# A change to a kernel

A Trainium2 kernel in Tile. Each change is traced through the code before it is run; then its result is given, and at the end why.

## The inputs

From the reference program:

~~~python
D_MODEL = 1024
BATCH = 1
SEQ = 256
DEPTH = 2
N_HEADS = 16
HEAD_DIM = D_MODEL // N_HEADS
D_FF = ((8 * D_MODEL // 3 + 127) // 128) * 128
CONV_WIDTH = 3
CHUNK = 64
Q_BLOCK = 128
N_A_LAYERS = DEPTH // 2
N_B_LAYERS = DEPTH - N_A_LAYERS
RMS_EPS = 1e-6
FORGET_BIAS = 3.0
N_MIXERS = 2
N_ATTN_LAYERS = (DEPTH + 1) // 2
N_REC_LAYERS = DEPTH // 2
HEAD_DIM_2 = 64
N_HEADS_2 = D_MODEL // HEAD_DIM_2
N_KV_HEADS = 2
GROUP = N_HEADS_2 // N_KV_HEADS
ATTN_WIDTH = N_HEADS_2 * HEAD_DIM_2
KV_WIDTH = N_KV_HEADS * HEAD_DIM_2
ATTN_IN = 2 * ATTN_WIDTH + 2 * KV_WIDTH
WINDOW = 128
ATTN_BLOCK = 128
ROPE_THETA = 500000.0
ROPE_DIM = HEAD_DIM_2 // 4
REC_HEADS = 8
REC_KEY_DIM = 128
REC_VALUE_DIM = D_MODEL // REC_HEADS
FORGET_DIM = REC_HEADS * REC_KEY_DIM
REC_WIDTH = REC_HEADS * REC_VALUE_DIM
REC_IN = 2 * FORGET_DIM + 2 * REC_WIDTH
REC_CHUNK = 32
NORM_EPS = 1e-6
_drawn_inputs = setup_inputs
def setup_inputs(seed=0):
    out = dict(first_inputs(seed))
    for name, value in second_inputs(seed + 1).items():
        if name != "x":
            out[name + "_2"] = value
    return out
def setup_inputs(seed=0):
    import zlib
    import numpy as np
    out = dict(_drawn_inputs(seed))
    spreads = {}
    factors = {'pre_norm_w_2': 3.141,
     'post_norm_w_2': 4.831,
     'attn_sinks_2': 5.254,
     'rec_lb_logits_2': 2.802,
     'rec_gnorm_w_2': 27.207,
     'attn_b_out_2': 8.0}
    for name, (base, spread) in spreads.items():
        noise = np.random.default_rng([zlib.crc32(name.encode()), seed]).standard_normal(out[name].shape)
        drawn = base * np.exp(spread * noise) if base else spread * noise
        out[name] = __import__('jax').numpy.asarray(drawn.astype(out[name].dtype))
    for name, factor in factors.items():
        out[name] = (out[name] * factor).astype(out[name].dtype)
    return out
~~~

## The kernel

This version passes the check below. Parts that the changes do not touch are left out, as marked.

~~~python
from contextlib import ExitStack
import numpy as np
import concourse.bass as bass
import concourse.tile as tile
from concourse import mybir
from concourse._compat import with_exitstack
F32 = mybir.dt.float32
F32R = mybir.dt.float32r
BF16 = mybir.dt.bfloat16
U8 = mybir.dt.uint8
I32 = mybir.dt.int32
AF = mybir.ActivationFunctionType
ALU = mybir.AluOpType
AX = mybir.AxisListType
P = 128
T = 256
D = 1024
KC = D // P
H = 16
DH = 64
DFF = 2816
NFF = DFF // P
EPS = 1e-6
NEG = -1.0e30
PCOLS = {}
_off = 0
for _n, _w in (
    ("sb_pre", 8), ("sb_post", 8), ("kv_g", 8), ("fox_pre", 8), ("fox_post", 8),
    ("ffn_pre0", 8), ("ffn_pre1", 8), ("ffn_post0", 8), ("ffn_post1", 8),
    ("pre2_0", 8), ("pre2_1", 8), ("post2_0", 8), ("post2_1", 8), ("b_out", 8),
    ("lg0", 8), ("lg1", 8), ("bq", 8), ("bz", 8), ("bk", 1), ("bv", 1),
    ("gn", 1), ("sinks", 16), ("b_f", 1),
    ("cw0", 4 * 2 * NFF), ("cw1", 4 * 2 * NFF),
):
    PCOLS[_n] = (_off, _w)
    _off += _w
NPAR = _off
LEVELS = (1, 2, 4, 8, 16, 32, 64)
FULL = 3
@with_exitstack
def tile_model(
    ctx: ExitStack, tc, x_t, par, pos, cf, cb, cm,
    w_qkv, w_o, w_kv, w_f, w_fq, w_fo, w_up, w_dn, w_ain, w_aout, w_rin, w_rout,
    out, dbg=None,
):
    nc = tc.nc
    V, S, G, PE = nc.vector, nc.scalar, nc.gpsimd, nc.tensor
    const = ctx.enter_context(tc.tile_pool(name="const", bufs=1))
    wraw = ctx.enter_context(tc.tile_pool(name="wraw", bufs=3))
    wspl = ctx.enter_context(tc.tile_pool(name="wspl", bufs=7))
    big = ctx.enter_context(tc.tile_pool(name="big", bufs=2))
    tmp = ctx.enter_context(tc.tile_pool(name="tmp", bufs=2))
    psum = ctx.enter_context(tc.tile_pool(name="psum", bufs=6, space=bass.MemoryType.PSUM))
    def bank(shape=(P, 2, T)):
        return psum.tile(list(shape), F32, tag="b", name="bank")
    def act_set(dt, name):
        return big.tile([P, KC, T], dt, tag="set", name=name, bufs=6)
    def t2(name, shape=(P, 2, T), dt=F32):
        return tmp.tile(list(shape), dt, tag="t2", name=name, bufs=16)
    hx = big.tile([P, KC, T], F32, tag="h", name="hx", bufs=2)
    pt = const.tile([P, NPAR], F32, name="pt")
    cft = const.tile([P, 4 * P + 2], F32, name="cft")
    cbt = const.tile([P, 9 * P + H], BF16, name="cbt")
    cmt = const.tile([P, FULL + 2, P], U8, name="cmt")
    rc, rs, rcq, rsq = [const.tile([P, T], F32, name=n) for n in ("rc", "rs", "rcq", "rsq")]
    wfh = const.tile([P, KC, H], F32R, name="wfh")
    wfl = const.tile([P, KC, H], F32R, name="wfl")
    mhalf = const.tile([P, 1], F32, name="mhalf")
    warm = const.tile([P, T], BF16, name="warm")
    negtri_r = const.tile([P, P], F32R, name="negtri_r")
    NP0 = 160
    def first_loads():
        nc.scalar.dma_start(pt[:, 0:NP0], par[:, 0:NP0])
        raws = feed.start()
        for q in range(4):
            nc.sync.dma_start(hx[:, 2 * q:2 * q + 2], x_t[:, 2 * q:2 * q + 2])
            for i in range(2):
                c = slice(q * 512, q * 512 + 512)
                (nc.scalar if q == 0 and i == 0 else nc.sync).dma_start(raws[i][:, c], srcs[i][:, c])
        V.memset(mhalf, -0.5)
        V.memset(warm, 1.0)
    def more_loads():
        nc.sync.dma_start(cft, cf)
        feed.load()
        nc.sync.dma_start(pt[:, NP0:], par[:, NP0:])
        stage = act_set(F32, "stage").rearrange("p c t -> p (c t)")
        nc.sync.dma_start(stage[:, 0:9 * P + H], cb)
        stage2 = act_set(F32, "stage2").rearrange("p c t -> p (c t)")
        nm = (FULL + 2) * P
        nc.sync.dma_start(stage2[:, 0:nm], cm)
        wf = stage2[:, nm:nm + P]
        nc.sync.dma_start(wf, w_f)
        nc.sync.dma_start(rcq.bitcast(I32), pos)
        def casts():
            V.tensor_copy(cbt, stage[:, 0:9 * P + H])
            V.tensor_copy(negtri_r, negtri)
        def later():
            V.tensor_copy(cmt.rearrange("p a b -> p (a b)"), stage2[:, 0:nm])
            split2(wf.rearrange("p (k c) -> p k c", k=KC), wfh, wfl)
        return casts, later
    ident = cft[:, 0:P]
    ones_d = cft[:, P:2 * P]
    negtri = cft[:, 2 * P:3 * P]
    negone = cft[:, 3 * P:4 * P]
    invf = cft[:, 4 * P:4 * P + 1]
    rsgn = cft[:, 4 * P + 1:4 * P + 2]
    identb = cbt[:, 0:P]
    m_strict = cbt[:, P:2 * P]
    m_causal = cbt[:, 2 * P:3 * P]
    m_gqa = cbt[:, 3 * P:6 * P]
    m_fox = cbt[:, 6 * P:9 * P]
    sel = cbt[:, 9 * P:9 * P + H]
    def pc(name, i=0, n=1):
        o, w = PCOLS[name]
        return pt[:, o + i:o + i + n]
    NH = 7
    NR = 3
    POOL_EVERY = 2
    srcs = []
    for g in range(4):
        srcs += [w_qkv[3 * g + i] for i in range(3)]
    srcs += [w_o[i] for i in range(4)]
    def ffn_srcs(layer):
        r, d = [], 0
        for j in range(NFF):
            r.append(w_up[layer, j])
            if j >= 5 and j % 2 == 1:
                r.append(w_dn[layer, d])
                d += 1
        r += [w_dn[layer, i] for i in range(d, NFF // 2)]
        return r
    srcs += ffn_srcs(0)
    for g in range(4):
        srcs += {0: [w_kv[i] for i in range(4)] + [w_fq[0]], 1: [w_fq[1]]}.get(g, [w_kv[2 * g], w_fq[g], w_kv[2 * g + 1]])
    srcs += [w_fo[i] for i in range(4)]
    srcs += ffn_srcs(1)
    srcs += [w_ain[i] for i in (0, 1, 5, 2, 6, 3, 7, 4, 8)]
    srcs += [w_aout[i] for i in range(4)]
    RIN = ("F0", "U0", "V0", "F1", "U1", "Z0", "V1", "F2", "U2", "Z1", "F3", "U3", "V2", "Z2", "V3", "Z3")
    srcs += [w_rin[4 * int(n[1]) + "FUVZ".index(n[0])] for n in RIN]
    srcs += [w_rout[i] for i in range(4)]
    NG = len(srcs)
    class Feed:
        def __init__(self):
            self.raw, self.hi, self.lo = {}, {}, {}
            self.loaded = 0
            self.pieces = 0
            self.split = 0
            self.pool = 0
            self.taken = 0
            self.done = set()
            self.late = None
        def load(self):
            while self.loaded < NG and self.loaded < self.split // 2 + NR and self.late is None:
                i = self.loaded
                self.raw[i] = wraw.tile([P, 2048], F32, tag="raw", name="raw")
                nc.sync.dma_start(self.raw[i], srcs[i])
                self.loaded += 1
        def start(self):
            for i in range(2):
                self.raw[i] = wraw.tile([P, 2048], F32, tag="raw", name="raw")
            self.loaded, self.pieces = 2, 4
            for p in range(4):
                self.hi[p] = wspl.tile([P, 1024], F32R, tag="whi", name="whi")
                self.lo[p] = wspl.tile([P, 1024], F32R, tag="wlo", name="wlo")
            return [self.raw[i] for i in range(2)]
        def quarter(self, q):
            for i in range(2):
                p, c = 2 * i + q // 2, slice(q % 2 * 512, q % 2 * 512 + 512)
                raw = self.raw[i][:, q * 512:q * 512 + 512]
                S.copy(self.hi[p][:, c], raw)
                V.tensor_tensor(self.lo[p][:, c], raw, self.hi[p][:, c].bitcast(F32), op=ALU.subtract)
            self.split = q + 1
        def flush(self):
            if self.late is not None:
                p, raw = self.late
                V.tensor_tensor(self.lo[p], raw, self.hi[p].bitcast(F32), op=ALU.subtract)
                self.late = None
        def pump(self, n=1):
            for _ in range(n):
# ... lines 181 to 186 left out
                self.hi[p] = wspl.tile([P, 1024], F32R, tag="whi", name="whi")
                self.lo[p] = wspl.tile([P, 1024], F32R, tag="wlo", name="wlo")
                raw = self.raw[i][:, half * 1024:half * 1024 + 1024]
                S.copy(self.hi[p], raw)
                if self.pool > 0 and p % POOL_EVERY == POOL_EVERY - 1:
                    G.tensor_tensor(self.lo[p], raw, self.hi[p].bitcast(F32), op=ALU.subtract)
                else:
                    self.late = (p, raw)
                self.pieces += 1
                self.split = self.pieces
        def need(self, p):
            while self.pieces <= p:
                q = self.pieces
                self.pump()
                assert self.pieces > q
            if self.late is not None and self.late[0] == p:
                self.flush()
    feed = Feed()
    class Gran:
        def __init__(self, k):
            self.i = feed.taken
            self.k = k // 2
            feed.taken += 1
            self.t = {}
        def get(self, k):
            half, kk = divmod(k, self.k)
            p = 2 * self.i + half
            if p not in self.t:
                feed.need(p)
                self.t[p] = [x[p].rearrange("p (k c) -> p k c", k=self.k) for x in (feed.hi, feed.lo)]
            return [x[:, kk] for x in self.t[p]]
        def end(self, half):
            feed.done.add(2 * self.i + half)
    class Lazy:
        def __init__(self, f):
            self.f, self.v = f, None
        def __call__(self):
            if self.v is None:
                self.v = self.f()
            return self.v
    def mm3(o, wh, wl, ah, al, first, last, tok=False, part=None):
        ps = [(wh, ah), (wl, ah), (wh, al)]
        for i in {None: (0, 1, 2), 0: (0, 1), 1: (2,)}[part]:
            w, x_ = ps[i][::-1] if tok else ps[i]
            PE.matmul(o, w, x_, start=(first and i == 0), stop=(last and i == 2), skip_group_check=True)
    def cols_unit(gr, bk, a, j, k, tok, part=None):
        def f():
# ... lines 234 to 244 left out
    def cols(a, tok=False, then=None):
        gr, bk = Gran(KC), Lazy(bank)
        us = [cols_unit(gr, bk, a, j, k, tok) for k in range(KC) for j in range(2)]
        if then is not None:
            us.append(lambda: then(bk()))
        return us
    def cols_outer(a, toks):
        gs = [(Gran(KC), Lazy(bank)) for _ in toks]
        per = [[cols_unit(gr, bk, a, j, k, tok, part) for part in range(2)
                for (gr, bk), tok in zip(gs, toks) for j in range(2)] for k in range(KC)]
        return per, [bk for _, bk in gs]
    def rows_unit(gr, acc, kk, c, act, first, last):
        def f():
            wh, wl = gr.get(kk)
            ah, al = act
            cs = slice(c * P, (c + 1) * P)
            mm3(acc()[c // 2][:, c % 2], wh[:, cs], wl[:, cs], ah, al, first and c % 2 == 0, last)
            if c == KC - 1:
                gr.end(kk)
        return f
    def rows(acc, acts, first=False):
        gr = Gran(2)
        return [rows_unit(gr, acc, kk, c, acts[kk], first and kk == 0, False)
                for kk in range(2) for c in range(KC)]
    def rows_last(acc, acts):
        gr = Gran(2)
        return [[rows_unit(gr, acc, kk, c, acts[kk], False, kk == 1) for kk in range(2)]
                for c in range(KC)]
# ... lines 273 to 281 left out
    cnt = [0]
    def run(units, slots=(), pool=0):
        n, m, done = len(units), len(slots), 0
        for i, u in enumerate(units):
            while done < m and done * n <= i * m:
                for f in slots[done]:
                    f()
                done += 1
            u()
            cnt[0] += 1
            feed.pool = pool - i
            if cnt[0] % 4 == 0:
                feed.pump()
        feed.pool = 0
        for sl in slots[done:]:
            for f in sl:
                f()
    def pipeline(items, stride, offs, start=lambda i: 0):
        m = len(items) - 1
        slots = [[] for _ in range(start(m) + m * stride + offs[max(len(st) for st in items) - 1] + 1)]
        for i, st in enumerate(items):
            for s, f in enumerate(st):
                slots[start(i) + i * stride + offs[s]].append(f)
        return slots
    def place(slots, n, unit, stages, step=1):
        at = -(-(unit + 1) * len(slots) // n)
        for i, f in enumerate(stages):
            slots[at + i * step].append(f)
    LOGEXP = "natural_log_exp_and_others"
    WARM = (11, 14)
    def keep_warm(n):
        b = bank((P, T))
        for _ in range(n):
            PE.matmul(b, warm[:, 0:P], warm, start=True, stop=True, skip_group_check=True)
    class SumSq:
        def __init__(self):
            self.run, self.tail, self.b = None, [], None
        def add(self, src, bias=0.0, tail=False):
            sq = tmp.tile([P, T], F32, tag="sq", name="sq", bufs=5)
# ... lines 321 to 325 left out
            else:
                nr = tmp.tile([P, T], F32, tag="sqr", name="sqr", bufs=2)
                G.tensor_tensor(nr, self.run, sq, op=ALU.add)
                self.run = nr
        def join(self):
            x, y = self.tail
            V.tensor_tensor(x, x, y, op=ALU.add)
            self.tail = [x]
        def cols(self, last):
            first = self.b is None
            xs = [self.run] if first else []
            if first:
                self.b = bank((P, 2, P))
            if last:
                xs += self.tail
            for i, x_ in enumerate(xs):
                for t in range(2):
                    PE.matmul(self.b[:, t], x_[:, t * P:(t + 1) * P], ones_d, start=(first and i == 0 and t == 0),
                              stop=(last and i == len(xs) - 1), skip_group_check=True)
    def rms_of(b, n, scale=1.0):
        r = tmp.tile([P, n], F32, tag="rcol", name="rcol", bufs=4)
        V.tensor_scalar(r, b[:, :, 0], scale, EPS, op0=ALU.mult, op1=ALU.add)
        G.tensor_tensor(r, r, mhalf.to_broadcast([P, n]), op=ALU.pow)
        return r
    def rms_rows(r):
        n = r.shape[1]
        b = bank((P, n * P))
        for i in range(n):
            PE.matmul(b[:, i * P:(i + 1) * P], r[:, i:i + 1].to_broadcast([P, P]), ident, start=(i == 0), stop=True, skip_group_check=True)
        return b
    def enter(chunk, gains, toks, table=None, before=None):
        sets = [(act_set(F32R, "ah"), act_set(F32R, "al")) for _ in gains]
        per, bks = cols_outer(sets[0], toks)
        ssq = SumSq()
        hs = []
        def split_hi(s, c):
            S.activation(sets[s][0][:, c], hs[c], AF.Copy, scale=pc(gains[s], c))
        def split_lo(s, c):
            ah, al = sets[s]
            V.scalar_tensor_tensor(al[:, c], hs[c], pc(gains[s], c), ah[:, c].bitcast(F32),
                                   op0=ALU.mult, op1=ALU.subtract)
        def products(c):
            for u in per[c]:
                u()
                cnt[0] += 1
        for c in range(KC + 1):
            if c < KC:
                if before is not None and c % 2 == 0:
                    before(c // 2)
                hs.append(chunk(c))
                split_hi(0, c)
            if c > 0:
                split_lo(0, c - 1)
                ssq.add(hs[c - 1])
                products(c - 1)
        rstd = tmp.tile([P, T], F32, tag="rstd", name="rstd", bufs=2)
        rcol = Lazy(lambda: rms_of(ssq.b, 2))
        box = {}
        def inv():
            rcol()
            if table is not None:
                S.preload_act_table_set(table)
        def rows_mm():
            box[0] = rms_rows(rcol())
        sl = [[], [lambda: ssq.cols(True)], [inv], [], [rows_mm], [lambda: V.tensor_copy(rstd, box[0])]]
        for s in range(1, len(gains)):
            sl += [[lambda c=c: split_hi(s, c), lambda c=c: split_lo(s, c)] for c in range(KC)]
        return sets, rstd, rcol, [b() for b in bks], sl
    def leave(h, acc, last_units, g, bias=None, last=False):
        ssq = SumSq()
        hn = big.tile([P, KC, T], F32, tag="h", name="hn", bufs=2)
        for i, c in enumerate((0, 2, 4, 6, 1, 3, 5, 7)):
            for u in last_units[c]:
                u()
            y = acc()[c // 2][:, c % 2]
            ssq.add(y, 0.0 if bias is None else pc(bias, c), i > 4)
            if bias is None:
                V.tensor_scalar(hn[:, c], y, pc(g, c), None, op0=ALU.mult)
            else:
                V.tensor_scalar(hn[:, c], y, pc(bias, c), pc(g, c), op0=ALU.add, op1=ALU.mult)
            if i == KC - 2:
                ssq.join()
        ssq.cols(False)
        keep_warm(2)
        ssq.cols(True)
        r = rms_of(ssq.b, 2)
        feed.pump(2)
        keep_warm(WARM[0])
        rb = rms_rows(r)
        if last:
            rs_ = tmp.tile([P, T], F32, tag="rstd", name="rb", bufs=2)
            S.copy(rs_, rb)
            for E, c, n in ((V, 0, 2), (G, 2, 1), (V, 3, 2), (G, 5, 1), (V, 6, 1), (V, 7, 1)):
                c = slice(c, c + n)
                t = t2("rt", (P, n, T))
                rr = (rs_ if E is G else rb).rearrange("p (o t) -> p o t", o=1).to_broadcast([P, n, T])
                E.tensor_tensor(t, hn[:, c], rr, op=ALU.mult)
                E.tensor_tensor(t, t, h[:, c], op=ALU.add)
                (nc.scalar if E is G else nc.sync).dma_start(out[:, c], t)
            return
        keep_warm(WARM[1])
        def chunk(c):
            t = tmp.tile([P, T], F32, tag="rt", name="rt", bufs=2)
            V.tensor_tensor(t, hn[:, c], rb, op=ALU.mult)
            V.tensor_tensor(hn[:, c], t, h[:, c], op=ALU.add)
            return hn[:, c]
        return hn, chunk
    def bc2(r):
        return r.rearrange("p (o t) -> p o t", o=1).to_broadcast([P, 2, T])
    def split2(src, hi, lo):
        S.copy(hi, src)
        V.tensor_tensor(lo, src, hi.bitcast(F32), op=ALU.subtract)
    def split_stages(src, hi, lo):
        return [lambda: S.copy(hi, src()),
                lambda: V.tensor_tensor(lo, src(), hi.bitcast(F32), op=ALU.subtract)]
    def acc_banks():
        return [bank() for _ in range(4)]
    dbgs = [0]
    def debug(h):
        if dbg is not None:
            nc.sync.dma_start(dbg[dbgs[0]], h)
            dbgs[0] += 1
# ... lines 448 to 450 left out
    MAGIC = 1.5 * 2.0 ** 23
    def rope_angles():
        ang, n = t2("ang", (P, T)), t2("rn", (P, T))
        def s0():
            V.tensor_copy(ang, rcq.bitcast(I32))
            V.tensor_scalar(ang, ang, invf, None, op0=ALU.mult)
            V.tensor_scalar(n, ang, float(1 / (2 * np.pi)), MAGIC, op0=ALU.mult, op1=ALU.add)
        def s1():
            V.tensor_scalar(n, n, MAGIC, None, op0=ALU.subtract)
            V.scalar_tensor_tensor(rs, n, -TWO_PI_1, ang, op0=ALU.mult, op1=ALU.add)
            V.scalar_tensor_tensor(rs, n, -TWO_PI_2, rs, op0=ALU.mult, op1=ALU.add)
        def s2():
            V.scalar_tensor_tensor(rs, n, -TWO_PI_3, rs, op0=ALU.mult, op1=ALU.add)
            V.tensor_scalar(rs, rs, 3.1415925, -3.1415925, op0=ALU.min, op1=ALU.max)
        def s3():
            S.activation(rc, rs, AF.Abs)
        def s4():
            V.tensor_scalar(rc, rc, -1.0, float(np.pi / 2), op0=ALU.mult, op1=ALU.add)
        return [s0, s1, s2, s3, s4]
    def rope_sines():
        S.preload_act_table_set("trig_and_small")
        S.activation(rs, rs, AF.Sin)
        S.activation(rc, rc, AF.Sin)
    def rope_tables():
        V.tensor_scalar(rs, rs, rsgn, None, op0=ALU.mult)
        V.tensor_scalar(rcq, rc, 0.125, None, op0=ALU.mult)
        V.tensor_scalar(rsq, rs, 0.125, None, op0=ALU.mult)
    lbA = const.tile([P, KC], F32, name="lbA")
    lbC = const.tile([P, KC], F32, name="lbC")
    lbD = const.tile([P, KC], F32, name="lbD")
    def lower_bounds():
        w = tmp.tile([P, 8, KC], F32, tag="lb", name="lb", bufs=1)
        l0, l1 = pc("lg0", 0, 8), pc("lg1", 0, 8)
        def s0():
            V.tensor_tensor(w[:, 0], l0, l1, op=ALU.max)
            V.tensor_tensor(w[:, 1], l0, w[:, 0], op=ALU.subtract)
            V.tensor_tensor(w[:, 2], l1, w[:, 0], op=ALU.subtract)
        def s1():
            S.activation(w[:, 1:3], w[:, 1:3], AF.Exp)
        def s2():
            V.tensor_tensor(w[:, 3], w[:, 1], w[:, 2], op=ALU.add)
            V.reciprocal(w[:, 3], w[:, 3])
        def s3():
            V.tensor_tensor(w[:, 1], w[:, 1], w[:, 3], op=ALU.mult)
            V.tensor_tensor(w[:, 2], w[:, 2], w[:, 3], op=ALU.mult)
        def s4():
            V.tensor_tensor(w[:, 4], w[:, 1], w[:, 2], op=ALU.add)
            V.tensor_tensor(w[:, 4], w[:, 4], w[:, 1], op=ALU.subtract)
        def s5():
            V.tensor_scalar(w[:, 5], w[:, 4], -1.0, 1.0, op0=ALU.mult, op1=ALU.add)
        def s6():
            for src, dst in ((w[:, 4], lbA), (w[:, 5], lbC)):
                V.tensor_scalar(dst, src, 2.0 ** -60, None, op0=ALU.max)
                V.tensor_scalar(src, src, 2.0 ** -60, NEG, op0=ALU.is_lt, op1=ALU.mult)
        def s7():
            for dst in (lbA, lbC):
                S.activation(dst, dst, AF.Ln)
        def s8():
            for src, dst in ((w[:, 4], lbA), (w[:, 5], lbC)):
                V.tensor_tensor(dst, dst, src, op=ALU.add)
        def s9():
            V.tensor_tensor(lbD, lbA, lbC, op=ALU.subtract)
        return [s0, s1, s2, s3, s4, s5, s6, s7, s8, s9]
    def pv(heads):
        b = bank((P, T))
        for s in range(2):
            for i, (v, w) in enumerate(heads):
                PE.matmul(b[64 * i:64 * i + 64, s * P:T], v(s), w()[:, s * T:(s + 1) * T - s * P], start=(s == 0),
                          stop=(s == 1), skip_group_check=True)
        return b
    LO = G
    STICK = (5, (0, 1, 3, 4, 5, 7, 8, 10, 11, 12))
    def stick(h, chunk):
        (a,), rstd, rcol, (bq, bk), sl = enter(chunk, ["sb_pre"], [False, False], LOGEXP, feed.quarter)
        oh, ol = act_set(F32R, "oh"), act_set(F32R, "ol")
        Q, K, W, OB, pair = {}, {}, {}, {}, {}
        def ev_q(g, b):
            Q[g] = t2("q")
            V.scalar_tensor_tensor(Q[g], b, 0.125, bc2(rstd), op0=ALU.mult, op1=ALU.mult)
        def ev_k(g, b):
            K[g] = t2("k")
            V.tensor_tensor(K[g], b, bc2(rstd), op=ALU.mult)
        def ev_v(g, b):
            W[g] = t2("v")
            for tt in range(2):
                S.activation(W[g][:, tt], b[:, tt], AF.Copy, scale=rcol()[:, tt:tt + 1])
        n = T + P
        def head(g, c, hh):
            o = 64 * hh
            st = {}
            def z_mm():
                ks, qs = K[g][o:o + 64, c], Q[g][o:o + 64, c]
                z = st["z"] = bank((P, 512))
                PE.matmul(z[:, 0:T], ks[:, 0:P], qs, start=True, stop=False, skip_group_check=True)
                PE.matmul(z[:, T:n], ks[:, P:T], qs[:, P:T], start=False, stop=False, skip_group_check=True)
                PE.matmul(z[:, 0:P], identb, m_strict, start=False, stop=False, skip_group_check=True)
                PE.matmul(z[:, T:n], identb, m_strict, start=False, stop=True, skip_group_check=True)
            def softplus():
                e = st["e"] = t2("e", (P, n))
                S.activation(e, st["z"][:, :n], AF.Abs)
                S.activation(e, e, AF.Exp, scale=-1.0)
                S.activation(e, e, AF.Ln, bias=1.0)
            def softplus2():
                sp = st["sp"] = t2("sp", (P, n))
                V.scalar_tensor_tensor(sp, st["z"][:, :n], 0.0, st["e"], op0=ALU.max, op1=ALU.add)
            def split_hi():
                st["hi"] = t2("sph", (P, n), F32R)
                S.copy(st["hi"], st["sp"])
            def split_lo():
                st["lo"] = t2("spl", (P, n), F32R)
                LO.tensor_tensor(st["lo"], st["sp"], st["hi"].bitcast(F32), op=ALU.subtract)
            def later_mm():
                z, sp = st["z"], st["sp"]
                PE.matmul(z[:, P:T], negone, sp[:, T:n], start=False, stop=False, skip_group_check=True)
                PE.matmul(z[:, 0:n], negtri_r, st["hi"], start=False, stop=False, skip_group_check=True)
                PE.matmul(z[:, 0:n], negtri_r, st["lo"], start=False, stop=True, skip_group_check=True)
            def weights():
                at = st["at"] = t2("at", (P, n))
                S.activation(at, st["z"][:, :n], AF.Exp)
            pair.setdefault((g, c), []).append((lambda s: W[g][:, s, c * P + o:c * P + o + 64], lambda: st["at"]))
            def pv_mm():
                OB[g, c] = pv(pair[g, c])
            r = [z_mm, softplus, softplus2, split_hi, split_lo, later_mm, weights]
            return r + ([pv_mm] + split_stages(lambda: OB[g, c], oh[:, 2 * g + c], ol[:, 2 * g + c]) if hh else [])
        run(cols(a, True, lambda b: ev_v(0, b)), sl + [[lambda: ev_q(0, bq)], [lambda: ev_k(0, bk)], [casts], []])
        acc = Lazy(acc_banks)
        kcs = [(oh[:, c], ol[:, c]) for c in range(KC)]
        us = []
        for g in range(1, 4):
            us += (cols(a, False, lambda b, g=g: ev_q(g, b)) + cols(a, False, lambda b, g=g: ev_k(g, b))
                   + cols(a, True, lambda b, g=g: ev_v(g, b)))
        for i in range(3):
            us += rows(acc, kcs[2 * i:2 * i + 2], i == 0)
        heads = [head(g, c, hh) for g in range(4) for c in range(2) for hh in range(2)]
        slots = pipeline(heads, *STICK)
        slots[20].append(later)
        for i, f in enumerate(lower_bounds() + rope_angles()):
            slots[28 + i].append(f)
        slots[-1].append(rope_sines)
        run(us, slots, len(us) - 16)
        return leave(h, acc, rows_last(acc, kcs[6:8]), "sb_post")
    def ffn(h, chunk, layer, side=()):
        (a,), rstd, _, bs, sl = enter(chunk, [f"ffn_pre{layer}"], [False, False], "gelu_apprx_tanh_and_others")
        cw = f"cw{layer}"
        acts = {}
        def conv(b, j):
            u, cv, ge, gu = t2("u"), t2("cv"), t2("ge", (P, T)), t2("gu", (P, T))
            if j % 4 == 0:
                acts["t"] = act_set(F32R, "hl")
            hi, lo = [acts["t"][:, 2 * (j % 4) + i] for i in range(2)]
            acts[j] = (hi, lo)
            def tap(s, t):
                i = 4 * (2 * j + s)
                n = 2 - t
                V.scalar_tensor_tensor(cv[:, s, n:T], u[:, s, 0:T - n], pc(cw, i + t), cv[:, s, n:T],
                                       op0=ALU.mult, op1=ALU.add)
            def s0():
                V.tensor_tensor(u, b, bc2(rstd), op=ALU.mult)
            def s1():
                for s in range(2):
                    i = 4 * (2 * j + s)
                    S.activation(cv[:, s], u[:, s], AF.Identity, scale=pc(cw, i + 2), bias=pc(cw, i + 3))
            def s2():
                tap(0, 1)
                tap(0, 0)
            def s3():
                S.activation(ge, cv[:, 0], AF.Gelu_apprx_tanh)
                tap(1, 1)
                tap(1, 0)
            def s4():
                V.tensor_tensor(gu, ge, cv[:, 1], op=ALU.mult)
            def s5():
                S.copy(hi, gu)
            def s6():
                V.tensor_tensor(lo, gu, hi.bitcast(F32), op=ALU.subtract)
            pend.extend([s0, s1, s2, s3, s4, s5, s6])
        pend = []
        def go(us):
            sl = [[f] for f in pend]
            pend.clear()
            run(us, sl, len(us) if j < NFF - 1 else 0)
        conv(bs[0], 0)
        conv(bs[1], 1)
        first = list(pend)
        pend[:] = [f for x in sl for f in x] + [f for x in zip(first[:7], first[7:]) for f in x]
        acc = Lazy(acc_banks)
        d = 0
        for j in range(2, NFF):
            if j == 12:
                pend.extend(side)
            go(cols(a, False, lambda b: conv(b, j)))
            if j % 2 == 1 and j >= 5:
                go(rows(acc, [acts[2 * d], acts[2 * d + 1]], d == 0))
                d += 1
# ... lines 645 to 648 left out
    def soft_pair(mask, zf, sinks, vs_of, done):
        st = {}
        w = [tmp.tile([P, 2, 2], F32, tag=f"nm{i}", name="nm", bufs=3) if i in (0, 1, 3) or sinks is not None else None
             for i in range(4)]
        n = T + P
        def z_mm():
            z = st["z"] = psum.tile([P, 2, 512], F32, tag="zz", name="zz", bufs=1)
            for i in range(2):
                PE.matmul(z[:, i, 0:n], identb, mask, start=True, stop=False, skip_group_check=True)
            fs = [zf(i) for i in range(2)]
            for j in range(len(fs[0])):
                for i in range(2):
                    c, x, y = fs[i][j]
                    PE.matmul(z[:, i, c], x, y, start=False, stop=(j == len(fs[0]) - 1), skip_group_check=True)
        def row_max():
            z = st["z"]
            neg = sinks is None
            V.reduce_max(w[0][:, 0], z[:, :, 0:P], axis=AX.X, negate=neg)
            V.reduce_max(w[0][:, 1], z[:, :, P:n], axis=AX.X, negate=neg)
            if not neg:
                nb = sinks[2].rearrange("p (o h) -> p o h", o=1).to_broadcast([P, 2, 2])
                V.scalar_tensor_tensor(w[0], w[0], -1.0, nb, op0=ALU.mult, op1=ALU.min)
        def exps(i):
            z = st["z"]
            p = st["p", i] = t2("p", (P, n))
            if sinks is not None:
                S.activation(w[2][:, :, i], w[0][:, :, i], AF.Exp, bias=sinks[i])
            for t, c in enumerate((slice(0, P), slice(P, n))):
                S.activation(p[:, c], z[:, i, c], AF.Exp, bias=w[0][:, t, i:i + 1], accum_out=w[1][:, t, i:i + 1])
        def norm():
            if sinks is not None:
                V.tensor_tensor(w[1], w[1], w[2], op=ALU.add)
            V.reciprocal(w[3], w[1])
            for i in range(2):
                p = st["p", i]
                V.tensor_scalar(p[:, 0:P], p[:, 0:P], w[3][:, 0, i:i + 1], None, op0=ALU.mult)
                V.tensor_scalar(p[:, P:], p[:, P:], w[3][:, 1, i:i + 1], None, op0=ALU.mult)
        def tr(i):
            p = st["p", i]
            tb = st["tb", i] = bank((P, 3, P))
            for j in range(3):
                PE.transpose(tb[:, j], p[:, j * P:(j + 1) * P], ident)
        def tr2(i):
            st["pT", i] = t2("pT", (P, T + P))
            S.copy(st["pT", i].rearrange("p (j t) -> p j t", j=3), st["tb", i])
        def pv_mm():
            done(pv([(lambda s, i=i: vs_of(i, s), lambda i=i: st["pT", i]) for i in range(2)]))
        return [z_mm, row_max, lambda: exps(0), lambda: exps(1), norm,
                lambda: tr(0), lambda: tr2(0), lambda: tr(1), lambda: tr2(1), pv_mm]
    FOX = (10, (0, 2, 4, 6, 8, 11, 12, 13, 14, 16, 17, 18))
    def fox(h, chunk):
# ... lines 700 to 702 left out
        def ev_q(g, b):
            Q[g] = t2("q")
            V.scalar_tensor_tensor(Q[g], b, 0.125, bc2(rstd), op0=ALU.mult, op1=ALU.mult)
        def ev_k(g, b):
            K[g] = t2("k")
            V.tensor_tensor(K[g], b, bc2(rstd), op=ALU.mult)
        def ev_v(g, b):
            W[g] = t2("v")
            for tt in range(2):
                S.activation(W[g][:, tt], b[:, tt], AF.Copy, scale=rcol()[:, tt:tt + 1])
# ... lines 713 to 715 left out
        g3 = tmp.tile([P, T], BF16, tag="g3", name="g3", bufs=1)
        xf, ef, one = t2("xf", (P, T)), t2("ef", (P, T)), t2("one", (P, T))
        def gate0():
            V.tensor_tensor(xf[:H], bf[:H], rstd[:H], op=ALU.mult)
            V.tensor_scalar(xf[:H], xf[:H], pc("b_f")[:H], -1.0, op0=ALU.add, op1=ALU.mult)
            V.memset(one[:H], 1.0)
            V.memset(g3, 0.0)
        def gate1():
            S.activation(ef[:H], xf[:H], AF.Abs)
            S.activation(ef[:H], ef[:H], AF.Exp, scale=-1.0)
            S.activation(ef[:H], ef[:H], AF.Ln, bias=1.0)
        def gate2():
            V.scalar_tensor_tensor(ef[:H], xf[:H], 0.0, ef[:H], op0=ALU.max, op1=ALU.add)
            V.tensor_tensor_scan(xf[:H], one[:H], ef[:H], 0.0, op0=ALU.mult, op1=ALU.add)
        def gate3():
            V.tensor_copy(g3[0:H], xf[:H])
            V.tensor_copy(ef[:H], g3[0:H])
            V.tensor_tensor(xf[:H], xf[:H], ef[:H], op=ALU.subtract)
        def gate4():
            V.tensor_copy(g3[32:32 + H], xf[:H])
            V.tensor_copy(ef[:H], g3[32:32 + H])
            V.tensor_tensor(xf[:H], xf[:H], ef[:H], op=ALU.subtract)
            V.tensor_copy(g3[64:64 + H], xf[:H])
        def heads(g, c):
            def zf(i):
                o, hd = 64 * i, 4 * g + 2 * c + i
                ks, qs = K[g][o:o + 64, c], Q[g][o:o + 64, c]
                sl = sel[0:96, hd:hd + 1].to_broadcast([96, P])
                c0, c1 = slice(0, P), slice(P, T + P)
                return [(c0, sl, g3[0:96, 0:P]), (c1, sl, g3[0:96, :]), (c0, qs[:, 0:P], ks[:, 0:P]), (c1, qs[:, P:T], ks)]
            def vs_of(i, s_):
                return W[g][:, s_, c * P + 64 * i:c * P + 64 * i + 64]
            return soft_pair(m_fox, zf, None, vs_of, lambda b: OB.__setitem__((g, c), b)) + split_stages(
                lambda: OB[g, c], oh[:, 2 * g + c], ol[:, 2 * g + c])
# ... lines 750 to 761 left out
        for i in range(3):
            us += rows(acc, kcs[2 * i:2 * i + 2], i == 0)
        run(us, pipeline([heads(g, c) for g in range(4) for c in range(2)], *FOX), len(us) - 16)
        return leave(h, acc, rows_last(acc, kcs[6:8]), "fox_post")
    SHUF = [((i + 8) % 16 if i < 16 else i) for i in range(32)]
    def silu_stages(dst, u, name, last=V):
        e = t2(name)
        return [lambda: S.activation(e, u, AF.Abs), lambda: S.activation(e, e, AF.Exp, scale=-1.0),
                lambda: S.activation(e, e, AF.Ln, bias=1.0), lambda: V.scalar_tensor_tensor(e, u, 0.0, e, op0=ALU.min, op1=ALU.subtract),
                lambda: S.activation(e, e, AF.Exp), lambda: last.tensor_tensor(dst, u, e, op=ALU.mult)]
    GQ = (7, (0, 1, 3, 4, 6, 8, 9, 10, 11, 12, 13, 14, 15), 10)
    def gqa(h, chunk):
# ... lines 774 to 776 left out
        kv = tmp.tile([P, 2, T], F32, tag="st0", name="kv", bufs=1)
        krv = tmp.tile([P, 2, T], F32, tag="st1", name="krv", bufs=1)
        nsink = tmp.tile([P, H], F32, tag="nsink", name="nsink", bufs=1)
# ... lines 780 to 783 left out
        def ev_kv(b):
            V.tensor_tensor(kv, b, bc2(rstd), op=ALU.mult)
            V.tensor_scalar(kv[:, 0], kv[:, 0], pc("bk"), None, op0=ALU.add)
            V.tensor_scalar(kv[:, 1], kv[:, 1], pc("bv"), None, op0=ALU.add)
        def rot_k():
            ksh = t2("ksh", (P, T))
            V.stream_shuffle(ksh, kv[:, 0], SHUF)
            V.tensor_tensor(ksh, ksh, rs, op=ALU.mult)
            V.tensor_tensor(kr, kv[:, 0], rc, op=ALU.mult)
            V.tensor_tensor(kr, kr, ksh, op=ALU.add)
        def tr_v():
            vb = bank((P, 2, P))
            for tt in range(2):
                PE.transpose(vb[:, tt], kv[:, 1, tt * P:(tt + 1) * P], ident)
            V.tensor_copy(vt, vb)
        def ev_z(g, b):
            u = t2("zu")
            f = silu_stages(zs[:, 2 * g:2 * g + 2], u, "ze", G)
            def bias():
                for c in range(2):
                    V.tensor_scalar(u[:, c], u[:, c], pc("bz", 2 * g + c), None, op0=ALU.add)
            silu[g] = [lambda: V.tensor_tensor(u, b, bc2(rstd), op=ALU.mult), bias] + f
        def ev_q(g, b):
            q, qs_ = t2("q"), t2("qsh")
            Q[g] = q
            def bias():
                for c in range(2):
                    V.tensor_scalar(q[:, c], q[:, c], pc("bq", 2 * g + c), None, op0=ALU.add)
            def rot():
                V.tensor_tensor(qs_, qs_, bc2(rsq), op=ALU.mult)
                V.tensor_tensor(q, q, bc2(rcq), op=ALU.mult)
            rope[g] = [lambda: V.tensor_tensor(q, b, bc2(rstd), op=ALU.mult), bias,
                       lambda: V.stream_shuffle(qs_, q, SHUF), rot,
                       lambda: V.tensor_tensor(q, q, qs_, op=ALU.add), lambda: ready.add(g)]
        def heads(g, c):
            j = 2 * g + c
            y = {}
            def zf(i):
                assert g in ready
                q, o = Q[g], 64 * i
                return [(slice(0, P), q[o:o + 64, c, 0:P], kr[o:o + 64, 0:P]), (slice(P, T + P), q[o:o + 64, c, P:T], kr[o:o + 64, :])]
            def gated():
                y[0] = t2("y", (P, T))
                V.tensor_tensor(y[0], OB[j], zs[:, j], op=ALU.mult)
            sinks = [pc("sinks", 8 * i + j) for i in range(2)] + [nsink[:, 2 * j:2 * j + 2]]
            return soft_pair(m_gqa, zf, sinks, lambda i, s_: vt[:, s_, 64 * i:64 * i + 64], lambda b: OB.__setitem__(j, b)) + [
                gated] + split_stages(lambda: y[0], oh[:, j], ol[:, j])
        def q_of(g):
            return [lambda k=k: rope[g][k]() for k in range(6)]
        def z_of(g):
            return [lambda k=k: silu[g][k]() for k in range(8)]
        ev_q(0, bq)
        run(cols(a, False, lambda b: ev_z(0, b)), sl + [[lambda: ev_kv(bkv)], [rope[0][0]], [rope[0][1]], [rot_k]], 99)
        us, ends = [], []
        for g in range(1, 4):
            us += cols(a, False, lambda b, g=g: ev_q(g, b))
            ends.append((len(us) - 1, q_of(g)))
            us += cols(a, False, lambda b, g=g: ev_z(g, b))
            ends.append((len(us) - 1, z_of(g)))
        acc = Lazy(acc_banks)
        kcs = [(oh[:, c], ol[:, c]) for c in range(KC)]
        for i in range(3):
            us += rows(acc, kcs[2 * i:2 * i + 2], i == 0)
        slots = pipeline([heads(g, c) for g in range(4) for c in range(2)], GQ[0], GQ[1], lambda i: GQ[2])
        place(slots, len(us), 0, [tr_v] + q_of(0)[2:])
        place(slots, len(us), 1, z_of(0))
        for unit, stages in ends:
            place(slots, len(us), unit, stages)
        run(us, slots, len(us) - 16)
        return leave(h, acc, rows_last(acc, kcs[6:8]), "post2_0", bias="b_out")
    REC = (6, (1, 5, 10, 13), (3, 6, 9, 13, 16, 18, 20, 22, 24), (24, 82, 138, 192))
    def hgrn(h, chunk):
        sts = []
        for i in range(2):
            st = tmp.tile([P, 2, 3, P], F32, tag=f"st{i}", name=f"st{i}", bufs=1)
            G.memset(st, 0.0)
            sts.append(st)
        (a,), rstd, rcol, (bf, bq), sl = enter(chunk, ["pre2_1"], [False, False])
        oh, ol = act_set(F32R, "oh"), act_set(F32R, "ol")
        F, U, W, ZU, ready = {}, {}, {}, {}, set()
        def ev(d, g, b):
            if g not in d:
                d[g] = t2("ev")
            V.tensor_tensor(d[g], b, bc2(rstd), op=ALU.mult)
        def ev_v(g, b):
            W[g] = t2("v")
            for tt in range(2):
                S.activation(W[g][:, tt], b[:, tt], AF.Copy, scale=rcol()[:, tt:tt + 1])
            ready.add(("v", g))
        states = [act_set(F32, "state") for _ in range(2)]
        def rec(g):
            st = sts[g % 2]
            X = {}
            kk, pp, rr, q = [states[g % 2][:, 2 * i:2 * i + 2] for i in range(4)]
            def gates():
                l, ls = t2("l"), t2("ls")
                def g1():
                    V.scalar_tensor_tensor(ls, F[g], 0.0, l, op0=ALU.min, op1=ALU.subtract)
                    V.tensor_tensor(F[g], ls, F[g], op=ALU.subtract)
                def g2():
                    G.memset(rr, 0.0)
                    for c in range(2):
                        i = 2 * g + c
                        S.activation(l[:, c], ls[:, c], AF.Abs, scale=-1.0, bias=lbD[:, i:i + 1])
                        V.tensor_scalar(pp[:, c], ls[:, c], lbC[:, i:i + 1], lbA[:, i:i + 1], op0=ALU.add, op1=ALU.max)
                def g3():
                    for c in range(2):
                        i = 2 * g + c
                        S.activation(kk[:, c], F[g][:, c], AF.Exp, bias=lbC[:, i:i + 1])
                return [lambda: S.activation(l, F[g], AF.Abs), lambda: S.activation(l, l, AF.Exp, scale=-1.0),
                        lambda: S.activation(l, l, AF.Ln, bias=1.0), g1, g2,
                        lambda: S.activation(l, l, AF.Exp, scale=-1.0), lambda: S.activation(l, l, AF.Ln, bias=1.0),
                        g3, lambda: G.tensor_tensor(pp, pp, l, op=ALU.add), lambda: ready.add(("k", g))]
            def query():
                return silu_stages(q, U[g], "qe", G) + [lambda: ready.add(("q", g))]
            def scores(lhs, rhs):
                b = bank((P, 2, 2, P))
                for c in range(2):
                    for tt in range(2):
                        s_ = slice(tt * P, (tt + 1) * P)
                        PE.matmul(b[:, c, tt], lhs[:, c, s_], rhs[:, c, s_], start=(c == 0 and tt == 0), stop=True, skip_group_check=True)
                return b
            def select(b, mask):
                mk = cmt[:, mask].rearrange("p (o t) -> p o t", o=1).to_broadcast([P, 2, P])
                for c in range(2):
                    V.copy_predicated(st[:, c, 0:3:2], mk, b[:, c])
            def diag_mm():
                assert ("k", g) in ready and ("q", g) in ready
                X["b", -1] = scores(kk, q)
            def views(li):
                m = (LEVELS + (P,))[li]
                def halves(t_):
                    r_ = t_.rearrange("p c (b two m) -> p (c b) two m", two=2, m=m)
                    return r_[:, :, 0], r_[:, :, 1]
                return m, halves
# ... lines 919 to 943 left out
            def lev_mm(li):
                def f():
# ... lines 946 to 948 left out
                    elif li < len(LEVELS):
                        m, b = LEVELS[li], X["b", FULL]
                        for c in range(2):
                            for tt in range(2):
                                for s_ in range(0, P, 2 * m):
                                    t = tt * P + s_
                                    PE.matmul(b[s_:s_ + m, c, tt, s_ + m:s_ + 2 * m], qk[:, c, t:t + m], qk[:, c, t + m:t + 2 * m],
                                              start=True, stop=True, skip_group_check=True)
                    else:
                        b = X["b", li] = bank((P, 2, P))
                        for c in range(2):
                            PE.matmul(b[:, c], qk[:, c, 0:P], qk[:, c, P:T], start=(c == 0), stop=True, skip_group_check=True)
                return f
            def lev_sel(li):
                def f():
                    if li < FULL:
                        select(X["b", li], li if li >= 0 else FULL + 1)
                    elif li == len(LEVELS) - 1:
                        select(X["b", FULL], FULL)
                    elif li == len(LEVELS):
                        S.copy(st[:, :, 1], X["b", li])
                return f
            def out_mm():
                ob = X["ob"] = bank()
                v = W[g]
                assert ("v", g) in ready
                for c in range(2):
                    vs = slice(c * P, (c + 1) * P)
                    PE.matmul(ob[:, c], v[:, 0, vs], st[:, c, 0:2].rearrange("p a t -> p (a t)"), start=(c == 0), stop=False, skip_group_check=True)
                    PE.matmul(ob[:, c, P:T], v[:, 1, vs], st[:, c, 2], start=False, stop=True, skip_group_check=True)
            def out_sq():
                X["sq"] = t2("osq")
                S.activation(X["sq"], X["ob"], AF.Square)
            def out_rms():
                sq = X["sq"]
                b = bank((P, 4, 2))
                for i in range(4):
                    PE.matmul(b[:, i], sq[:, i // 2, (i % 2) * P:(i % 2 + 1) * P], ones_d[:, 0:2], start=(i == 0), stop=True, skip_group_check=True)
                X["rc"] = rms_of(b, 4, float(D // P))
            def out_row():
                X["rb"] = rms_rows(X["rc"])
            def out_row2():
                X["rn"] = t2("orn")
                S.copy(X["rn"].rearrange("p c t -> p (c t)"), X["rb"])
            def out_norm():
                y = X["y"] = t2("y")
                V.scalar_tensor_tensor(y, X["ob"], pc("gn"), X["rn"], op0=ALU.mult, op1=ALU.mult)
            def out_gate():
                assert ("z", g) in ready
                G.tensor_tensor(X["y"], X["y"], ZU[g], op=ALU.mult)
            c = slice(2 * g, 2 * g + 2)
            body = {0: [diag_mm], 3: [lev_sel(-1)]}
            def at(k, f):
                body.setdefault(k, []).append(f)
            nl = len(LEVELS) + 1
            for i in range(nl):
                for k, f in zip(REC[1], (lev_exp, lev_mul, lev_mm, lev_sel)):
                    at(REC[0] * i + k, f(i))
            end = REC[0] * (nl - 1) + REC[1][-1]
            for k, f in zip(REC[2], [out_mm, out_sq, out_rms, out_row, out_row2, out_norm, out_gate]
                            + split_stages(lambda: X["y"], oh[:, c], ol[:, c])):
                at(end + k, f)
# ... lines 1011 to 1013 left out
        def ev_z(g, b):
            u, ZU[g] = t2("zu"), t2("zs")
            return [lambda: V.tensor_tensor(u, b, bc2(rstd), op=ALU.mult)] + silu_stages(ZU[g], u, "ze", G) + [
                lambda: ready.add(("z", g))]
# ... lines 1018 to 1036 left out
        n = len(us)
        slots = [[] for _ in range(n)]
        for g in range(4):
            for k, fs in recs[g][2].items():
                slots[min(REC[3][g] + k, n - 1)] += fs
        def start(at, f, step):
            def go():
                for i, x in enumerate(f()):
                    slots[at + i * step].append(x)
            slots[at].insert(0, go)
        for at, f, step in late:
            start(at, f, step)
        run(us, slots, 16)
        leave(h, acc, rows_last(acc, kcs[6:8]), "post2_1", last=True)
    with tc.manual_schedule():
# ... lines 1052 to 1059 left out
def _vec(a):
    return a.reshape(8, P).T
def _cols(w, order):
    k = w.shape[0] // P
    w = np.concatenate([w[:, s:s + n] for s, n in order], axis=1)
    g = w.shape[1] // 256
    return np.ascontiguousarray(w.reshape(k, P, g, 256).transpose(2, 1, 0, 3)).reshape(g, P, k * 256)
def _rows(w):
    g = w.shape[0] // 256
    return np.ascontiguousarray(w.reshape(g, 2, P, 1024).transpose(0, 2, 1, 3)).reshape(g, P, 2048)
# ... lines 1070 to 1084 left out
    after = np.where(i[None, :] > i[:, None], 0.0, NEG)
# ... lines 1086 to 1096 left out
def _arrays(x, sb_pre_g, sb_w_qkv, sb_w_o, sb_post_g, kv_norm_g, w_kvf, b_f, fox_pre_g, fox_w_q,
# ... lines 1098 to 1101 left out
    def put(name, a):
        o, w = PCOLS[name]
        par[:a.shape[0], o:o + w] = a
# ... lines 1105 to 1126 left out
    up = [(c * DFF + j * P, P) for j in range(NFF) for c in range(2)]
    heads = [(b + DH * (8 * s + j), DH) for b in (0, 1280) for j in range(8) for s in range(2)]
    ain = [(1024, 256)] + heads
    rin = [(c * 1024 + g * 256, 256) for g in range(4) for c in (1, 0, 2, 3)]
    wao = attn_w_out_2[0].reshape(2, 8, DH, D).transpose(1, 0, 2, 3).reshape(D, D)
# ... lines 1132 to 1146 left out
_OUTS = [((P, KC, T), "float32")]
def kernel(**inputs):
# ... lines 1149 to 1153 left out
    for name, a in host.items():
        arrays[f"in_{name}_dram"] = a
        args.append(nc.dram_tensor(f"in_{name}_dram", a.shape, mybir.dt.from_np(a.dtype), kind="ExternalInput").ap())
    for i, (shape, dtype) in enumerate(_OUTS):
        dt = mybir.dt.from_np(np.dtype(dtype))
        args.append(nc.dram_tensor(f"out_{i}_dram", shape, dt, kind="ExternalOutput").ap())
# ... lines 1160 to 1165 left out
~~~

## The check

Each version is built for the chip and then run in the instruction-level simulator with its race detector on. The run must end, and the outputs must be finite and agree with the reference within bounds. A version can fail by a data race, a semaphore race, a deadlock, NaN or inf, wrong values, a read of memory that it has not written, or a refusal by the build. The simulator fills memory that was never written with NaN and refuses most reads of bytes that still belong to an earlier tile. Tile gives a tile its slot at its first write; tiles of one tag take their slots in the order in which the code first writes them, while other ready work may be reordered; a deadlock over slots is found when the kernel is built. The race detector takes semaphore waits and drains, with what follows from them, as order. Queue order serves between TensorE's matmuls and transposes, except in the row-tile case below; on another engine it does not order a compute instruction's write after an earlier compute instruction's read, whatever the distance. It also counts as data races, when nothing orders them, two engines on one PSUM bank and 32-partition quadrant, reads included; two matmuls from different row tiles of one tiling mode into one bank and quadrant; and two Pool instructions in which different Q7 cores both read or both write the same 16 partitions, the cores being counted from each operand's start partition. A wait on an engine's compute instruction covers its earlier compute instructions. Most reads of SBUF or PSUM bytes last written under another tensor's name are refused, padding included.

## Change 1, to the kernel above

~~~diff
--- before.py
+++ after.py
@@ -519,7 +519,7 @@
                           stop=(s == 1), skip_group_check=True)
         return b
     LO = G
-    STICK = (5, (0, 1, 3, 4, 5, 7, 8, 10, 11, 12))
+    STICK = (5, (0, 1, 3, 4, 5, 8, 9, 11, 12, 13))
     def stick(h, chunk):
         (a,), rstd, rcol, (bq, bk), sl = enter(chunk, ["sb_pre"], [False, False], LOGEXP, feed.quarter)
         oh, ol = act_set(F32R, "oh"), act_set(F32R, "ol")
~~~

### Trace

1. The diff has one hunk. `STICK` keeps stride 5. Offsets for `later_mm`, `weights`, `pv_mm` and the two `split_stages` go from 7, 8, 10, 11, 12 to 8, 9, 11, 12, 13. The first five stages stay at 0, 1, 3, 4, 5. The moved stages touch PSUM tag "b" (`z`, the `pv` bank), tag "t2" (`sph`, `spl`, `sp`, `at`), and the `oh`/`ol` sets.

2. Slot count. `pipeline` gives 15*5 + 13 + 1 = 89 slots, where it gave 88. Units: nine `cols` of 16+1 make 153, and three `rows` of 16 make 48, so n = 201. `run` issues slot s before the first unit i with i*89 >= s*201.

3. Are Q, K and W filled in before a head uses them? Head 4 starts at slot 20, before unit 46; `ev_k(1)` is unit 33. Head 8 starts at slot 40, before unit 91; `ev_k(2)` is unit 84. Head 12 starts at slot 60, before unit 136; `ev_k(3)` is unit 135. This is tight, but the key exists. W[3] is written at unit 152, and the first `pv_mm` of g=3 is slot 65+11 = 76, before unit 172. Closed.

4. Do `rows` units read `oh`/`ol` after they are written? Chunk 5 is finished by head 11 at slot 55+13 = 68, before unit 154, while `kcs[4:6]` starts at unit 185. Chunk 7 ends at slot 88, inside this `run`, ahead of `rows_last`. `slots[-1].append(rope_sines)` lands in slot 88 and the rope stages end at slot 42. Closed.

5. PSUM capacity: tag "b" has `bufs=6`. A `z` bank lives from offset 0 to `weights`, which reads it at offset 9. A `pv` bank lives from offset 11 to the second of the `split_stages` at 13, for odd heads. A `cols` bank lives until its evacuation. The four `acc` banks are first written at `rows` units c = 0, 2, 4, 6, which are units 153, 155, 157, 159, and they stay live into `leave`.

6. Before `acc`: at a `pv_mm` of head i the live banks are z of i+1 and i+2, the pv bank, and one or two projection banks. That is within 6.

7. As `acc` opens: unit 153 follows slot 67. Live are z12 (slots 60 to 69), z13 (65 to 74) and pv11 (66 to 68). Slot 68 is before unit 154, slot 69 before 156, slot 70 before 159. With pv11 and z12 released, z13, z14 and acc0 to acc3 make 6 at unit 159. This fits.

8. Slot 75, before unit 170: z15 is first written. z13 was last read by `weights` at slot 74. Live: four acc, z14, z15, so 6. It fits, possibly with a wait on that read, which depends only on earlier TensorE work.

9. Slot 76, before unit 172: `pv_mm` of head 13 (65+11) takes a new `bank((P, T))`, the seventh. Which bank can be released? acc0 to acc3 stay live until `leave`. z15 ends at slot 84. z14 ends at its `weights`, slot 70+9 = 79. That ScalarE read needs `later_mm` of head 14, which accumulates into z14 at slot 78. `later_mm` is TensorE work issued after `pv_mm` of head 13. So the pv matmul waits for z14's release, and z14's release waits for a matmul behind it on the same queue.

10. Did the old offsets have the same seventh bank? There `pv_mm` of head 13 came at slot 75, ahead of z15 in the same slot because `pipeline` appends items in order. Live then were four acc, z14 and pv13. z15 was the seventh and waited for pv13, whose readers are the `S.copy` at slot 76 and the VectorE subtract at slot 77; neither needs a later matmul. Hence the old schedule drains and the new one closes a cycle.

11. Could reordering free it? The body runs under `with tc.manual_schedule():`, which points to the code's order being kept. The Trainium skill says TensorE pulls only LDWEIGHTS ahead and its MATMULs start and complete in program order, so the hardware cannot pass the blocked matmul either. Whether the builder keeps the code's order is the residual doubt.

12. Other moved accesses: `split_stages` still follow `pv_mm`, and `later_mm` still follows `split_lo`. Tile orders these by semaphores, so no race arises.

13. Weighing: the one fault found is the slot cycle on tag "b" at `pv_mm` of head 13, certain if code order holds on TensorE, and found when the kernel is built. The forecast is a deadlock.

Verdict before the run: it deadlocks (chance of passing: 8 in 100).

### Result

The version deadlocked.

~~~text
DeadlockException: Deadlock detected!
Tile bank_1409 (needed by I-1410, InstMatmult from kernel.py::518) is waiting for a slot of tag 'b' of pool 'psum' (bufs=6); all of that tag's slots are held by bank_1296, bank_1297, bank_1298, bank_1299, bank_1336, bank_1393.
Tile raw_1481 (needed by I-1482, InstDMACopy from kernel.py::157) is waiting for a slot of tag 'raw' (without tag= or offset=, a tile's tag is its name) of pool 'wraw' (bufs=3); all of that tag's slots are held by raw_1195, raw_1312, raw_1401.
If the tiles on a line above must be live at the same time, raise bufs= for their tag or give some of them another tag.
  line 1160, in kernel: with tile.TileContext(nc) as tc:
~~~

## Trying a fix

Step 9 found it: bank_1409 is pv13, bank_1296 to bank_1299 acc, bank_1336 z14, bank_1393 z15; raw_1481 is the load stalled behind. The set-off is `pv_mm` at 11; at 10 it precedes z15, and `later_mm` and `weights` keep their delay.

~~~diff
--- before.py
+++ after.py
@@ -520,5 +520,5 @@
         return b
     LO = G
-    STICK = (5, (0, 1, 3, 4, 5, 8, 9, 11, 12, 13))
+    STICK = (5, (0, 1, 3, 4, 5, 8, 9, 10, 11, 12))
     def stick(h, chunk):
         (a,), rstd, rcol, (bq, bk), sl = enter(chunk, ["sb_pre"], [False, False], LOGEXP, feed.quarter)
~~~

At slot 75 pv13 takes z13's bank, whose last reader is at slot 74; z15 then waits for the splits at slots 76 and 77, as in the passing version. Slots return to 88. `weights` at 9 holds z12 until slot 69, before acc3 at unit 159, so six banks suffice. The longer lives of `sp`, `sph` and `spl` give about 10 of 16 "t2" slots, the smaller risk. Chance of passing: 91 in 100.

The patched version passed the check.

The patch cures the fault: `pv_mm` of head 13 is back ahead of `z_mm` of head 15, and the build and the simulation pass; it was not run on a chip. It gives up the delay of `pv_mm` and both splits, so `weights` and `pv_mm` are one slot apart. Raising `bufs` is closed: tag "b" takes six PSUM banks and "zz" the other two. The pass bears out neither the "t2" count nor the reading of the `raw` line.

## Why change 1 failed

The deciding rule comes from the check's statement, together with the code's order on TensorE under `tc.manual_schedule()`: Tile gives a tile its slot at its first write, and tiles of one tag are first written in code order; with TensorE's order kept too, `later_mm` of head 14 cannot go ahead of the waiting `pv_mm` of head 13. The Trainium skill adds that MATMULs start in program order. What protected the original was the order inside slot 75: `pipeline` appends head 13's `pv_mm` before head 15's `z_mm`, and the two splits that free the pv bank need no later matmul.

On a chip. The build stops while the instructions are being ordered, so no program exists and nothing reaches a chip.

The trace in hindsight. Steps 9 and 10 decided it, and both hold. Recounted: 201 units, 89 slots, slot 76 before unit 172, units 153, 155, 157 and 159 for the accumulators.

Step 11 left open whether `tc.manual_schedule()` keeps the code's order; the deadlock, and the pass of the patched version with `pv_mm` ahead again, are consistent with it. The trace did not mention the `raw` wait of the second message line, which is likely a consequence. The patched version showed no second fault.

To carry over. When a software-pipeline offset moves, list which tiles of a bounded tag are live at each first write, in code order and within a slot too, above all while long-lived accumulators hold slots. Check that the release of the awaited slot does not need, directly or through other waits, an instruction issued later on the waiting engine or the first write of a later tile of that tag.
